# A change to a kernel

A Trainium2 kernel in Tile for eight cores. Each change is traced through the code before it is run; then its result is given, and at the end why.

## The inputs

From the reference program:

~~~python
D_MODEL = 4096
BATCH = 1
SEQ = 256
DEPTH = 1
D_MIX = D_MODEL
MLSTM_WIDTH = D_MIX // 2
MLSTM_HEADS = 4
MLSTM_V_DIM = MLSTM_WIDTH // MLSTM_HEADS
MLSTM_QK_DIM = MLSTM_V_DIM // 2
MLSTM_QK_WIDTH = MLSTM_HEADS * MLSTM_QK_DIM
MLSTM_CHUNK = 64
CONV_WIDTH = 4
NSA_WIDTH = D_MIX - MLSTM_WIDTH
NSA_HEAD_DIM = 128
NSA_HEADS = NSA_WIDTH // NSA_HEAD_DIM
NSA_KV_GROUPS = 4
NSA_HPG = NSA_HEADS // NSA_KV_GROUPS
NSA_KV_WIDTH = NSA_KV_GROUPS * NSA_HEAD_DIM
CMP_BLOCK = 32
CMP_STRIDE = 16
SLC_BLOCK = 64
SLC_TOP_N = 16
WINDOW = 512
QUERY_BLOCK = 64
FORCE_BONUS = 1000.0
REL_BUCKETS = 32
REL_MAX_EXACT = REL_BUCKETS // 2
REL_MAX_DISTANCE = 1024
RMS_EPS = 1e-6
NEG_LOGIT = -1e30
SPLIT_SIZES = (
    MLSTM_QK_WIDTH, MLSTM_QK_WIDTH, MLSTM_WIDTH, MLSTM_WIDTH, MLSTM_WIDTH,
    MLSTM_HEADS, MLSTM_HEADS,
    NSA_WIDTH,
    NSA_KV_WIDTH, NSA_KV_WIDTH,
    NSA_KV_WIDTH, NSA_KV_WIDTH,
    NSA_KV_WIDTH, NSA_KV_WIDTH,
    3 * NSA_HEADS,
    NSA_WIDTH,
)
def setup_float32(seed: int = 0) -> dict:
    key = jax.random.key(0)
    ks = jax.random.split(key, 16)
    nrm = jax.random.normal
    f32 = jnp.float32
    return {
        "x": nrm(ks[0], (BATCH, SEQ, D_MODEL), f32),
        "norm_gain": 1.0 + 0.02 * nrm(ks[1], (D_MODEL,), f32),
        "w_in": nrm(ks[2], (D_MODEL, IN_COLS), f32) * D_MODEL ** -0.5,
        "w_conv": nrm(ks[3], (CONV_WIDTH, 2 * MLSTM_QK_WIDTH), f32) * CONV_WIDTH ** -0.5,
        "b_igate": 0.1 * nrm(ks[4], (MLSTM_HEADS,), f32),
        "b_fgate": 3.0 + 0.5 * nrm(ks[5], (MLSTM_HEADS,), f32),
        "mlstm_norm_gain": 1.0 + 0.02 * nrm(ks[6], (MLSTM_WIDTH,), f32),
        "cmp_k_pos": 0.1 * nrm(ks[7], (CMP_BLOCK, NSA_HEAD_DIM), f32),
        "cmp_k_w1": nrm(ks[8], (CMP_BLOCK, NSA_HEAD_DIM, NSA_HEAD_DIM), f32) * (CMP_BLOCK * NSA_HEAD_DIM) ** -0.5,
        "cmp_k_w2": nrm(ks[9], (NSA_HEAD_DIM, NSA_HEAD_DIM), f32) * NSA_HEAD_DIM ** -0.5,
        "cmp_v_pos": 0.1 * nrm(ks[10], (CMP_BLOCK, NSA_HEAD_DIM), f32),
        "cmp_v_w1": nrm(ks[11], (CMP_BLOCK, NSA_HEAD_DIM, NSA_HEAD_DIM), f32) * (CMP_BLOCK * NSA_HEAD_DIM) ** -0.5,
        "cmp_v_w2": nrm(ks[12], (NSA_HEAD_DIM, NSA_HEAD_DIM), f32) * NSA_HEAD_DIM ** -0.5,
        "rel_bias": 0.5 * nrm(ks[13], (REL_BUCKETS, NSA_HEADS), f32),
        "w_out": nrm(ks[14], (D_MIX, D_MODEL), f32) * D_MIX ** -0.5,
        "final_norm_gain": 1.0 + 0.02 * nrm(ks[15], (D_MODEL,), f32),
    }
def setup_float32(seed=0):
    import zlib
    import numpy as np
    out = dict(_drawn_inputs(seed))
    spreads = {}
    factors = {'norm_gain': 3.787,
     'b_igate': 8.0,
     'mlstm_norm_gain': 7.184,
     'cmp_k_pos': 8.0,
     'cmp_k_w1': 2.716,
     'cmp_k_w2': 2.771,
     'cmp_v_pos': 5.289,
     'final_norm_gain': 2.826}
    for name, (base, spread) in spreads.items():
        noise = np.random.default_rng([zlib.crc32(name.encode()), seed]).standard_normal(out[name].shape)
        drawn = base * np.exp(spread * noise) if base else spread * noise
        out[name] = jnp.asarray(drawn.astype(out[name].dtype))
    for name, factor in factors.items():
        out[name] = (out[name] * factor).astype(out[name].dtype)
    return out
def setup_inputs():
    return {k: jnp.asarray(v).astype(jnp.bfloat16) for k, v in setup_float32(0).items()}
~~~

## The kernel

This version passes the check below. Parts that the changes do not touch are left out, as marked.

~~~python
import numpy as np
from concourse import bass, mybir
BF = mybir.dt.bfloat16
F32 = mybir.dt.float32
ACTF = mybir.ActivationFunctionType
ALU = mybir.AluOpType
AX = mybir.AxisListType
KT = 32
KG = 4
EPS = 1e-6
NEG = -1e30
C_MQ, C_MK, C_MV, C_MO, C_MZ, C_MG = 0, 1024, 2048, 4096, 6144, 8192
C_AQ, C_CK, C_CV, C_SK, C_SV, C_WK, C_WV = 8200, 10248, 10760, 11272, 11784, 12296, 12808
C_AG, C_AZ = 13320, 13368
# ... lines 15 to 49 left out
    return np.ascontiguousarray(a).astype(ml_dtypes.bfloat16)
def kernel(tc, ins, outs):
    nc = tc.nc
# ... lines 53 to 58 stand in the diff
    cb_d = nc.inline_tensor(_bf16(_bf16_consts()), name="cbf")
    cf_d = nc.inline_tensor(_f32_consts(), name="cf32")
    oh_np, mk_np = _onehot()
# ... lines 62 to 66 left out
    cp = tc.sbuf_pool(name="cp", bufs=1)
    sp = tc.sbuf_pool(name="sp", bufs=2)
    accp = tc.psum_pool(name="acc", bufs=5)
    wkp = tc.psum_pool(name="wk", bufs=3)
    dp = tc.tile_pool(name="dp", bufs=1, space=bass.MemoryType.DRAM)
    def ps_acc(name):
        return acc.tile([128, 512], F32, name=name, tag="acc")
    def ps_wk(name, dt=F32):
        n = 512 if dt == F32 else 1024
# ... lines 76 to 93 stand in the diff
        grow = cpool.tile([32, 128], BF, name="grow")
        nc.gpsimd.dma_start(out=cb[:], in_=cb_d[:, :])
        nc.gpsimd.dma_start(out=grow[:], in_=ins["norm_gain"][:].rearrange("(j p) -> j p", p=128))
        onesf = cpool.tile([128, 128], F32, name="onesf")
        nc.vector.memset(onesf[:], 1.0)
        mhalf = cpool.tile([128, 2], F32, name="mhalf")
        nc.vector.memset(mhalf[:], -0.5)
        gps = ps_wk("gps", BF)
        nc.tensor.transpose(gps[:, 0:32], grow[:], ident[0:32, 0:32])
        gainT = cpool.tile([128, 32], F32, name="gainT")
        nc.vector.tensor_copy(out=gainT[:], in_=gps[:, 0:32])
        xr = cpool.tile([128, 2, 4096], BF, name="xr", tag="big16")
        xg = cpool.tile([128, KT, 256], BF, name="xg")
        ssq = cpool.tile([128, 2, KG], F32, name="ssq")
        def xload(kg):
            nc.sync.dma_start(
                out=xr[:, :, kg * 1024:(kg + 1) * 1024],
                in_=x[0, :, kg * 1024:(kg + 1) * 1024].rearrange("(i p) n -> p i n", p=128))
        def xpiece(kg):
            for half in range(2):
                tp = ps_wk("xtp", BF)
                for jj in range(4):
                    k = kg * 8 + half * 4 + jj
                    for i in range(2):
                        nc.tensor.transpose(tp[:, jj * 256 + i * 128:jj * 256 + (i + 1) * 128], xr[:, i, k * 128:(k + 1) * 128], ident)
                for jj in range(4):
                    k = kg * 8 + half * 4 + jj
                    src = tp[:, jj * 256:(jj + 1) * 256]
                    if jj % 2 == 0:
                        nc.vector.tensor_scalar(out=xg[:, k, :], in0=src, scalar1=gainT[:, k:k + 1], scalar2=None, op0=ALU.mult)
                    else:
# ... lines 125 to 131 stand in the diff
        Y0 = cpool.tile([128, 4, 256], F32, name="Y0")
        wz = [cpool.tile([128, 8, 512], BF, name=f"wz{i}") for i in range(KG)]
        RB = cpool.tile([128, 256], F32, name="RB")
        rcol = cpool.tile([128, 2], F32, name="rcol")
        identf = cpool.tile([128, 128], F32, name="identf")
        nc.gpsimd.dma_start(out=identf[:], in_=cf_d[:, 512:640])
        def bcast_rows(col, name):
            dg = spool.tile([128, 2, 128], F32, name="dg" + name, tag="dg")
            for i in range(2):
                nc.vector.tensor_scalar(out=dg[:, i, :], in0=identf[:], scalar1=col[:, i:i + 1], scalar2=None, op0=ALU.mult)
            ps = ps_wk("bc" + name)
            nc.tensor.matmul(ps[:, 0:256], lhsT=onesf[:], rhs=dg[:].rearrange("p a b -> p (a b)"), start=True, stop=True)
            return ps
        def emit_rstd():
            mv = spool.tile([128, 2], F32, name="mv", bufs=1)
            nc.vector.tensor_reduce(out=mv[:], in_=ssq[:], axis=AX.X, op=ALU.add)
            nc.vector.tensor_scalar(out=mv[:], in0=mv[:], scalar1=1.0 / 4096, scalar2=EPS, op0=ALU.mult, op1=ALU.add)
            nc.gpsimd.tensor_tensor(out=rcol[:], in0=mv[:], in1=mhalf[:], op=ALU.pow)
            bps = bcast_rows(rcol, "r")
            nc.vector.tensor_copy(out=RB[:], in_=bps[:, 0:256])
        def cm_mms(ps, wt, kg, cols, first, last, off=0):
            for j in range(8):
                for ci, c in enumerate(cols):
                    p = ps[ci // 2]
                    nc.tensor.matmul(
                        p[:, (ci % 2) * 256:(ci % 2) * 256 + 256],
                        lhsT=wt[:, j, c:c + 128],
                        rhs=xg[:, kg * 8 + j, :],
                        start=(first and j == 0 and ci % 2 == 0),
                        stop=(last and j == 7 and (ci % 2 == 1 or ci == len(cols) - 1)),
                    )
        def z_tile(q, name):
            ps = ps_acc(name)
            for kg in range(KG):
                cm_mms([ps], wz[kg], kg, [q * 128], kg == 0, kg == KG - 1)
            return ps
        yT = cpool.tile([128, 4, 256], BF, name="yT")
        wo4 = [cpool.tile([128, 8, 512], BF, name=f"wout{q}") for q in range(4)]
        xs = cpool.tile([128, 2, 512], BF, name="xs")
        fg = cpool.tile([128, 512], BF, name="fg")
        def load_tail():
            for q in range(4):
# ... lines 174 to 188 stand in the diff
            pen = cf[:, 640:768]
            rows = ap.tile([20, 128], BF, name="rows", bufs=1)
            nc.gpsimd.dma_start(out=rows[0:8, :], in_=ins["w_conv"][:, bass.ds(h * 256, 256)].rearrange("w (a p) -> w a p", p=128))
            nc.gpsimd.dma_start(out=rows[8:16, :], in_=ins["w_conv"][:, bass.ds(h * 256 + 1024, 256)].rearrange("w (a p) -> w a p", p=128))
            nc.gpsimd.dma_start(out=rows[16:20, :], in_=ins["mlstm_norm_gain"][bass.ds(h * 512, 512)].rearrange("(a p) -> a p", p=128))
# ... lines 194 to 208 stand in the diff
                wload(nc.sync, wz[kg][:], h * 512 + C_MZ, 512, kg)
            load_tail()
# ... lines 211 to 227 stand in the diff
                        lt = xg[:, k, i * 128:(i + 1) * 128]
                        nc.tensor.matmul(vps[i][:], lhsT=lt, rhs=wv[kg][:, j, :], start=(k == 0), stop=(k == KT - 1))
# ... lines 230 to 236 stand in the diff
                nc.vector.tensor_scalar(out=gs[:, i, :], in0=gp[:, i * 8:i * 8 + 8], scalar1=rcol[:, i:i + 1], scalar2=None, op0=ALU.mult)
            ic = ap.tile([128, 2], F32, name="ic", bufs=1)
            fc = ap.tile([128, 2], F32, name="fc", bufs=1)
            nc.vector.tensor_tensor(out=ic[:].unsqueeze(2), in0=gs[:, :, bass.ds(h, 1)], in1=bif[:, 0:1].unsqueeze(1).to_broadcast([128, 2, 1]), op=ALU.add)
            nc.vector.tensor_tensor(out=fc[:].unsqueeze(2), in0=gs[:, :, bass.ds(h + 4, 1)], in1=bif[:, 1:2].unsqueeze(1).to_broadcast([128, 2, 1]), op=ALU.add)
            fa = ap.tile([128, 2], F32, name="fa", bufs=1)
            nc.scalar.activation(out=fa[:], in_=fc[:], func=ACTF.Abs)
            nc.scalar.activation(out=fa[:], in_=fa[:], func=ACTF.Exp, scale=-1.0)
            nc.scalar.activation(out=fa[:], in_=fa[:], func=ACTF.Ln, bias=1.0)
            nlf = ap.tile([128, 2], F32, name="nlf", bufs=1)
            nc.vector.scalar_tensor_tensor(out=nlf[:], in0=fc[:], scalar=0.0, in1=fa[:], op0=ALU.min, op1=ALU.subtract)
            nc.vector.tensor_scalar(out=nlf[:], in0=nlf[:], scalar1=-1.0, scalar2=None, op0=ALU.mult)
            ib = ap.tile([128, 2, 128], F32, name="ib", bufs=1)
            nb = ap.tile([128, 2, 128], F32, name="nb", bufs=1)
            for i in range(2):
                nc.vector.tensor_scalar(out=ib[:, i, :], in0=onesf[:], scalar1=ic[:, i:i + 1], scalar2=None, op0=ALU.mult)
                nc.vector.tensor_scalar(out=nb[:, i, :], in0=onesf[:], scalar1=nlf[:, i:i + 1], scalar2=None, op0=ALU.mult)
            aps = ps_wk("aps")
            nc.tensor.matmul(aps[:, 0:256], lhsT=nb[:, 0, :], rhs=U[0], start=True, stop=False)
            nc.tensor.matmul(aps[:, 0:256], lhsT=nb[:, 1, :], rhs=U[1], start=False, stop=False)
# ... lines 257 to 269 left out
            nc.vector.tensor_copy(out=abc[:], in_=aps[:])
# ... lines 271 to 274 left out
            nc.scalar.activation(out=em[:], in_=em[:], func=ACTF.Exp)
            dt = ap.tile([128, 384], F32, name="dt", bufs=1)
            nc.vector.tensor_tensor(out=dt[:, 0:128], in0=M[:, 0:128], in1=pen, op=ALU.add)
            nc.vector.tensor_copy(out=dt[:, 128:256], in_=M[:, 128:256])
            nc.vector.tensor_tensor(out=dt[:, 256:384], in0=M[:, 128:256], in1=pen, op=ALU.add)
            nc.scalar.activation(out=dt[:, 0:256], in_=dt[:, 0:256], func=ACTF.Exp, scale=-1.0, bias=acol[:, 0:1])
            nc.scalar.activation(out=dt[:, 256:384], in_=dt[:, 256:384], func=ACTF.Exp, scale=-1.0, bias=acol[:, 1:2])
# ... lines 282 to 288 stand in the diff
                    r = (0 if ct < 2 else 8) + w * 2 + ct % 2
                    return wcol[:, r:r + 1]
                nc.vector.tensor_scalar(out=cv[:], in0=ci[:, 4:260], scalar1=wc(3), scalar2=None, op0=ALU.mult)
                for w in range(3):
                    nc.vector.scalar_tensor_tensor(out=cv[:], in0=ci[:, w + 1:w + 257], scalar=wc(w), in1=cv[:], op0=ALU.mult, op1=ALU.add)
                th = ap.tile([128, 256], F32, name="cth", tag="cth")
                nc.scalar.activation(out=th[:], in_=cv[:], func=ACTF.Tanh, scale=0.5)
                nc.vector.scalar_tensor_tensor(out=qkT[:, ct, :], in0=th[:], scalar=1.0, in1=cv[:], op0=ALU.add, op1=ALU.mult)
            V = ap.tile([128, 2, 512], BF, name="V", bufs=1)
            for i in range(2):
                nc.scalar.activation(out=V[:, i, :], in_=vps[i][:], func=ACTF.Copy, scale=rcol[:, i:i + 1])
            sT = ps_wk("sT")
# ... lines 301 to 305 left out
            nc.vector.scalar_tensor_tensor(out=pT[:], in0=sT[:, 0:384], scalar=1.0 / 64, in1=dt[:], op0=ALU.mult, op1=ALU.mult)
            onesb = ap.tile([128, 128], BF, name="onesb", bufs=1)
            nc.vector.memset(onesb[:], 1.0)
            qn = ps_wk("qn")
            nc.tensor.matmul(qn[:, 0:256], lhsT=onesb[:], rhs=pT[:, 0:256], start=True, stop=False)
            nc.tensor.matmul(qn[:, 128:256], lhsT=onesb[:], rhs=pT[:, 256:384], start=False, stop=True)
            den = ap.tile([128, 256], F32, name="den", bufs=1)
# ... lines 313 to 319 stand in the diff
                nc.tensor.matmul(nps[:, 128:256], lhsT=V[:, 1, q * 128:(q + 1) * 128], rhs=pT[:, 256:384], start=False, stop=True)
                nc.scalar.activation(out=num[:, q, :], in_=nps[:, 0:256], func=ACTF.Copy)
            op_ = [ps_acc("o0"), ps_acc("o1")]
            for kg in range(KG):
                cm_mms(op_, wo[kg], kg, [0, 128, 256, 384], kg == 0, kg == KG - 1)
            u2 = num
            sqb = ap.tile([128, 4, 256], BF, name="sqb", bufs=1)
            rr = ps_wk("rr")
            for q in range(4):
                os_ = ap.tile([128, 256], F32, name="os", tag="zs")
                nc.vector.tensor_tensor(out=os_[:], in0=op_[q // 2][:, (q % 2) * 256:(q % 2) * 256 + 256], in1=RB[:], op=ALU.mult)
                th = ap.tile([128, 256], F32, name="oth", tag="zth")
                nc.scalar.activation(out=th[:], in_=os_[:], func=ACTF.Tanh, scale=0.5)
                nc.vector.scalar_tensor_tensor(out=u2[:, q, :], in0=th[:], scalar=1.0, in1=num[:, q, :], op0=ALU.add, op1=ALU.mult)
                nc.scalar.activation(out=sqb[:, q, :], in_=u2[:, q, :], func=ACTF.Square)
                nc.tensor.matmul(rr[:, 0:256], lhsT=onesb[:], rhs=sqb[:, q, :], start=(q == 0), stop=(q == 3))
            vr = ap.tile([128, 256], F32, name="vr", bufs=1)
            nc.vector.scalar_tensor_tensor(out=vr[:], in0=rr[:, 0:256], scalar=1.0 / 512, in1=den[:], op0=ALU.mult, op1=ALU.add)
# ... lines 338 to 353 stand in the diff
            bm = ap.tile([4, 1024], BF, name="bm", bufs=1)
# ... lines 355 to 388 stand in the diff
                    bps = ps_wk("bvp")
                    nc.tensor.matmul(bps[0:4, :], lhsT=rbias[:], rhs=oh[:, i * 512:(i + 1) * 512], start=True, stop=True)
                    nc.vector.tensor_tensor(out=bv[:, i * 512:(i + 1) * 512], in0=bps[0:4, :], in1=bm[:, i * 512:(i + 1) * 512], op=ALU.add)
                bvd = dpool.tile([4, 1024], BF, name="bvd")
                nc.gpsimd.dma_start(out=bvd[:], in_=bv[:])
# ... lines 394 to 438 stand in the diff
            def score(u):
                b, i, hds = units[u]
                nh = len(hds)
                w = 512 // nh
# ... lines 443 to 449 stand in the diff
                P = ap.tile([128, 512], BF, name="P", tag="P", bufs=3)
                sm = ap.tile([128, 4], F32, name="sm", tag="sm", bufs=4)
                for n, hd in enumerate(hds):
                    nc.scalar.activation(out=P[:, n * w:(n + 1) * w], in_=S[:, n * w:(n + 1) * w], func=ACTF.Exp, bias=nm[:, n:n + 1], accum_out=sm[:, n:n + 1])
                nc.vector.reciprocal(out=sm[:, 0:nh], in_=sm[:, 0:nh])
                nc.vector.tensor_tensor(out=sm[:, 0:nh], in0=sm[:, 0:nh], in1=ggv[:, i, hds[0]:hds[0] + nh, 1 + b], op=ALU.mult)
                for n, hd in enumerate(hds):
                    nc.vector.tensor_scalar(out=P[:, n * w:(n + 1) * w], in0=P[:, n * w:(n + 1) * w], scalar1=sm[:, n:n + 1], scalar2=None, op0=ALU.mult)
                Ps[u] = P
            def turn(u):
# ... lines 460 to 462 left out
                P = Ps.pop(u)
                tp = ps_wk("tp", BF)
                for n, hd in enumerate(hds):
                    for s in range(i + 1):
                        c = (s * nh + n) * 128
                        nc.tensor.transpose(tp[:, c:c + 128], P[:, n * w + s * 128:n * w + s * 128 + 128], ident)
                for s in range(i + 1):
# ... lines 470 to 494 stand in the diff
            def hidden(i):
                hp = ps_wk("hp")
                for l in range(32):
                    nc.tensor.matmul(hp[:, 0:15], lhsT=w1[i][:, l, :], rhs=cpTs[i][:, l, :], start=(l == 0), stop=(l == 31))
                hth = ap.tile([128, 15], F32, name="hth", tag="hth")
                nc.scalar.activation(out=hth[:], in_=hp[:, 0:15], func=ACTF.Tanh, scale=0.5)
                nc.vector.tensor_scalar(out=hth[:], in0=hth[:], scalar1=0.5, scalar2=0.5, op0=ALU.mult, op1=ALU.add)
                ht = ap.tile([128, 15], BF, name="ht", tag="ht")
                nc.vector.tensor_tensor(out=ht[:], in0=hp[:, 0:15], in1=hth[:], op=ALU.mult)
                hT[i] = ht
            kcT = ap.tile([128, 15], BF, name="kcT", bufs=1)
            vc = ap.tile([15, 128], BF, name="vc", bufs=1)
            def second(i):
                kvp = ps_wk("kvp")
                if i == 0:
                    nc.tensor.matmul(kvp[:, 0:15], lhsT=w2[:, 0, :], rhs=hT[0][:], start=True, stop=True)
                    nc.vector.tensor_copy(out=kcT[:], in_=kvp[:, 0:15])
                else:
                    nc.tensor.matmul(kvp[0:15, 0:128], lhsT=hT[1][:], rhs=w2[:, 1, :], start=True, stop=True)
                    nc.vector.tensor_copy(out=vc[:], in_=kvp[0:15, 0:128])
            Pcb = ap.tile([128, 8, 16], BF, name="Pcb", bufs=1)
            def cscore():
                Sc = ps_wk("Sc")
                for i in range(2):
                    for hd in range(4):
                        o = Sc[:, (i * 4 + hd) * 16:(i * 4 + hd) * 16 + 15]
                        nc.tensor.matmul(o, lhsT=QT[:, hd, i * 128:(i + 1) * 128], rhs=kcT[:], start=True, stop=False)
                        nc.tensor.matmul(o, lhsT=Bc[:, hd, i * 128:(i + 1) * 128], rhs=jrev[0:15, 113:128], start=False, stop=True)
                Scv = Sc[:, 0:128].rearrange("p (a n) -> p a n", n=16)[:, :, 0:15]
                cm = ap.tile([128, 8], F32, name="cm", bufs=1)
                nc.vector.tensor_reduce(out=cm[:], in_=Scv, axis=AX.X, op=ALU.max)
                Pc = ap.tile([128, 8, 16], F32, name="Pc", bufs=1)
                nc.vector.tensor_tensor(out=Pc[:, :, 0:15], in0=Scv, in1=cm[:].unsqueeze(2).to_broadcast([128, 8, 15]), op=ALU.subtract)
                nc.scalar.activation(out=Pc[:, :, 0:15], in_=Pc[:, :, 0:15], func=ACTF.Exp)
                cs = ap.tile([128, 8], F32, name="cs", bufs=1)
                nc.vector.tensor_reduce(out=cs[:], in_=Pc[:, :, 0:15], axis=AX.X, op=ALU.add)
                nc.vector.reciprocal(out=cs[:], in_=cs[:])
                for i in range(2):
                    nc.vector.scalar_tensor_tensor(out=cs[:, i * 4:i * 4 + 4], in0=cs[:, i * 4:i * 4 + 4], scalar=tm[:, i:i + 1], in1=ggv[:, i, :, 0], op0=ALU.mult, op1=ALU.mult)
                nc.vector.tensor_tensor(out=Pcb[:, :, 0:15], in0=Pc[:, :, 0:15], in1=cs[:].unsqueeze(2).to_broadcast([128, 8, 15]), op=ALU.mult)
            PcT = ap.tile([15, 8, 128], BF, name="PcT", bufs=1)
            def cturn():
                ctp = ps_wk("ctp", BF)
                for a in range(8):
                    nc.tensor.transpose(ctp[0:15, a * 128:(a + 1) * 128], Pcb[:, a, 0:15], ident)
                nc.vector.tensor_copy(out=PcT[:], in_=ctp[0:15, :].rearrange("p (a t) -> p a t", a=8))
            def values(hp2):
                ops = ps_acc("ops")
                for n in range(2):
                    hd = hp2 * 2 + n
                    for i in range(2):
                        o = ops[:, n * 256 + i * 128:n * 256 + (i + 1) * 128]
                        first = True
                        for b in range(2):
                            for s in range(i + 1):
                                nc.tensor.matmul(o, lhsT=Vt[:, s, b, :], rhs=PT[:, b, i + s, hd, :], start=first, stop=False)
# ... lines 551 to 603 stand in the diff
            fin = [fpool.tile([128, 8, 258], F32, name=f"fin{i}") for i in range(2)]
            fps = [None, None]
            with tc.collective(replica_groups=[list(range(8))], shared_outs=[every[:]], sems=3) as cc:
                s01, s2, s3 = cc.sems
# ... lines 608 to 614 stand in the diff
            def out_mms(i, q):
                for r in range(8):
# ... lines 617 to 623 left out
            with tc.collective(replica_groups=[list(range(8))], shared_outs=[fin[0][:], fin[1][:]], sems=2) as cc:
              for i, s in ((0, cc.sems[0]), (1, cc.sems[1])):
                  yo = fpool.tile([128, 512], F32, name=f"yo{i}")
                  nc.vector.tensor_tensor(out=yo[:], in0=fps[i][:], in1=xs[:, i, :], op=ALU.add)
                  junk = fpool.tile([128, 512], F32, name=f"junk{i}")
                  sq = fpool.tile([128, 1], F32, name=f"fsq{i}")
                  nc.scalar.activation(out=junk[:], in_=yo[:], func=ACTF.Square, accum_out=sq[:])
                  nc.vector.tensor_tensor(out=pay[:, i, 0:256].bitcast(BF), in0=yo[:], in1=fg[:], op=ALU.mult)
                  nc.vector.tensor_copy(out=pay[:, i, 256:257], in_=sq[:])
                  nc.vector.memset(pay[:, i, 257:258], 0.0)
                  cc.remote_dma_broadcast_einops(fin[i][:], pay[:, i, :], remote_sem=s, repeat="R p f -> S p R f")
                  cc.wait_inc(s, 16, acquire=[fin[i][:]])
# ... lines 636 to 647 left out
~~~

## The check

Each version is built for the chip and then run in the instruction-level simulator with its race detector on. The run must end, and the outputs must be finite and agree with the reference within bounds. A version can fail by a data race, a semaphore race, a deadlock, NaN or inf, wrong values, a read of memory that it has not written, or a refusal by the build. The simulator fills memory that was never written with NaN and refuses most reads of bytes that still belong to an earlier tile. Tile gives a tile its slot at its first write; tiles of one tag take their slots in the order in which the code first writes them, while other ready work may be reordered; a deadlock over slots is found when the kernel is built.

## Change 1, to the kernel above

~~~diff
--- before.py
+++ after.py
@@ -53,6 +53,8 @@
     pid = nc.partition_id()
     role = pid % 2
     h = pid // 2
+    hodd = h % 2
+    hhi = pid // 4
     x = ins["x"]
     w_in = ins["w_in"]
     out = outs[0]
@@ -76,18 +78,14 @@
         return wk.tile([128, n], dt, name=name, tag="wk")
     with cp as cpool, sp as spool, accp as acc, wkp as wk, dp as dpool:
         def wtile(pool, name):
-            return pool.tile([128, 8, 512], BF, name=name, tag="w", bufs=6)
+            return pool.tile([128, 8, 512], BF, name=name, tag="w", bufs=4)
         def wload(eng, dst, col, n, kg, a=0, b=8):
             r = kg * 1024
             eng.dma_start(
                 out=dst[:, a:b, :],
                 in_=w_in[r + a * 128:r + b * 128, bass.ds(col, n)].rearrange("(j p) n -> p j n", p=128),
             )
-        def wsteps():
-            for kg, a, b in ((0, 0, 4), (0, 4, 8), (1, 0, 4), (1, 4, 8), (2, 0, 8), (3, 0, 8)):
-                if kg < 2 and a == 4:
-                    xload(kg + 2)
-                yield nc.sync, kg, a, b
+        STEPS = ((0, 0, 4), (0, 4, 8), (1, 0, 4), (1, 4, 8), (2, 0, 8), (3, 0, 8))
         cb = cpool.tile([128, 256], BF, name="cb")
         ident = cb[:, 0:128]
         jrev = cb[:, 128:256]
@@ -125,7 +123,7 @@
                         nc.scalar.activation(out=xg[:, k, :], in_=src, func=ACTF.Copy, scale=gainT[:, k:k + 1])
         def xsq(kg):
             for i in range(2):
-                sq = spool.tile([128, 1024], BF, name="sq", tag="sq")
+                sq = spool.tile([128, 1024], BF, name="sq", tag="sq", bufs=1)
                 nc.scalar.activation(out=sq[:], in_=xr[:, i, kg * 1024:(kg + 1) * 1024], func=ACTF.Square, accum_out=ssq[:, i, kg:kg + 1])
         xload(0)
         xload(1)
@@ -174,15 +172,30 @@
                 nc.sync.dma_start(out=wo4[q][:], in_=ins["w_out"][:, :].rearrange("(b q p) n -> p q b n", q=4, p=128)[:, q, :, :])
             nc.sync.dma_start(out=xs[:], in_=x[0, :, bass.ds(pid * 512, 512)].rearrange("(i p) n -> p i n", p=128))
             nc.sync.dma_start(out=fg[:], in_=ins["final_norm_gain"][bass.ds(pid * 512, 512)].partition_broadcast(128))
-        def z_gate(q, ps):
+        G = cpool.tile([128, 4, 256], F32, name="G")
+        pk = cpool.tile([128, 8, 512], BF, name="pk")
+        nc.gpsimd.memset(pk[:], 0.0)
+        rcv = cpool.tile([128, 8, 512], BF, name="rcv")
+        def z_pre(q, ps):
             zs = spool.tile([128, 256], F32, name="zs", tag="zs")
             nc.vector.tensor_tensor(out=zs[:], in0=ps[:, 0:256], in1=RB[:], op=ALU.mult)
             th = spool.tile([128, 256], F32, name="zth", tag="zth")
             nc.scalar.activation(out=th[:], in_=zs[:], func=ACTF.Tanh, scale=0.5)
-            g = spool.tile([128, 256], F32, name="zg", tag="zg")
-            nc.vector.scalar_tensor_tensor(out=g[:], in0=th[:], scalar=1.0, in1=zs[:], op0=ALU.add, op1=ALU.mult)
-            nc.vector.tensor_tensor(out=yT[:, q, :], in0=g[:], in1=Y0[:, q, :], op=ALU.mult)
+            nc.vector.scalar_tensor_tensor(out=G[:, q, :], in0=th[:], scalar=1.0, in1=zs[:], op0=ALU.add, op1=ALU.mult)
+        def z_fin(q):
+            nc.vector.tensor_tensor(out=yT[:, q, :], in0=G[:, q, :], in1=Y0[:, q, :], op=ALU.mult)
+        vcs = cpool.tile([128, 2], F32, name="vcs")
+        wcol = cpool.tile([128, 20], F32, name="wcol")
+        QT = cpool.tile([128, 4, 256], BF, name="QT")
+        gg = cpool.tile([128, 2, 12], F32, name="gg")
+        Bt = cpool.tile([128, 4, 256], BF, name="Bt")
+        Bc = cpool.tile([15, 4, 256], BF, name="Bc")
+        tm = cpool.tile([128, 2], F32, name="tm")
+        w2 = cpool.tile([128, 2, 128], BF, name="w2")
+        posT = cpool.tile([128, 2, 32], F32, name="posT")
         def mlstm_arm(ap):
+            wg = ap.tile([128, KT, 8], BF, name="wg", bufs=1)
+            nc.gpsimd.dma_start(out=wg[:], in_=w_in[:, C_MG:C_MG + 8].rearrange("(j p) n -> p j n", p=128))
             cf = ap.tile([128, 768], F32, name="cf", bufs=1)
             nc.gpsimd.dma_start(out=cf[:], in_=cf_d[:, :])
             U = [cf[:, 0:256], cf[:, 256:512]]
@@ -194,15 +207,16 @@
             bif = ap.tile([128, 2], BF, name="bif", bufs=1)
             nc.gpsimd.dma_start(out=bif[:, 0:1], in_=ins["b_igate"][bass.ds(h, 1)].partition_broadcast(128))
             nc.gpsimd.dma_start(out=bif[:, 1:2], in_=ins["b_fgate"][bass.ds(h, 1)].partition_broadcast(128))
-            wg = ap.tile([128, KT, 8], BF, name="wg", bufs=1)
-            nc.gpsimd.dma_start(out=wg[:], in_=w_in[:, C_MG:C_MG + 8].rearrange("(j p) n -> p j n", p=128))
             wqk = [wtile(ap, f"wqk{i}") for i in range(KG)]
             wv = [wtile(ap, f"wv{i}") for i in range(KG)]
-            for eng, kg, a, b in wsteps():
-                wload(eng, wqk[kg][:, :, 0:256], h * 256 + C_MQ, 256, kg, a, b)
-                wload(eng, wqk[kg][:, :, 256:512], h * 256 + C_MK, 256, kg, a, b)
-                wload(eng, wv[kg][:], h * 512 + C_MV, 512, kg, a, b)
             wo = [wtile(ap, f"wo{i}") for i in range(KG)]
+            for kg, a, b in STEPS:
+                wload(nc.sync, wqk[kg][:, :, 0:256], h * 256 + C_MQ, 256, kg, a, b)
+                wload(nc.sync, wqk[kg][:, :, 256:512], h * 256 + C_MK, 256, kg, a, b)
+                if kg < 2 and a == 0:
+                    xload(kg + 2)
+            for kg in range(KG):
+                wload(nc.sync, wv[kg][:], h * 512 + C_MV, 512, kg)
             for kg in range(KG):
                 wload(nc.sync, wo[kg][:], h * 512 + C_MO, 512, kg)
             for kg in range(KG):
@@ -211,17 +225,15 @@
             qk = [ps_acc("qk0"), ps_acc("qk1")]
             vps = [ps_acc("v0"), ps_acc("v1")]
             gp = ps_acc("gp")
-            for kg in range(KG):
-                if kg == 0:
-                    xpiece(0)
+            xpiece(0)
+            for kg in range(KG):
                 if kg < 3:
                     xpiece(kg + 1)
-                    if kg == 2:
-                        for g in range(KG):
-                            xsq(g)
-                else:
+                xsq(kg)
+                cm_mms(qk, wqk[kg], kg, [0, 128, 256, 384], kg == 0, kg == KG - 1)
+            for kg in range(KG):
+                if kg == 1:
                     emit_rstd()
-                cm_mms(qk, wqk[kg], kg, [0, 128, 256, 384], kg == 0, kg == KG - 1)
                 for j in range(8):
                     k = kg * 8 + j
                     for i in range(2):
@@ -230,7 +242,6 @@
                         nc.tensor.matmul(gp[:, i * 8:i * 8 + 8], lhsT=lt, rhs=wg[:, k, :], start=(k == 0 and i == 0), stop=(k == KT - 1 and i == 1))
             rps = ps_wk("rps", BF)
             nc.tensor.transpose(rps[:, 0:20], rows[:], ident[0:20, 0:20])
-            wcol = ap.tile([128, 20], F32, name="wcol", bufs=1)
             nc.vector.tensor_copy(out=wcol[:], in_=rps[:, 0:20])
             gs = ap.tile([128, 2, 8], F32, name="gs", bufs=1)
             for i in range(2):
@@ -282,7 +293,7 @@
             qkT = ap.tile([128, 4, 256], BF, name="qkT", bufs=1)
             for ct in range(4):
                 ci = ap.tile([128, 260], F32, name="ci", tag="ci")
-                nc.gpsimd.memset(ci[:, 0:4], 0.0)
+                nc.vector.memset(ci[:, 0:4], 0.0)
                 nc.vector.tensor_tensor(out=ci[:, 4:260], in0=qk[ct // 2][:, (ct % 2) * 256:(ct % 2) * 256 + 256], in1=RB[:], op=ALU.mult)
                 cv = ap.tile([128, 256], F32, name="cv", tag="cv")
                 def wc(w):
@@ -313,7 +324,7 @@
             nc.scalar.activation(out=den[:], in_=qn[:, 0:256], func=ACTF.Abs)
             nc.vector.tensor_tensor(out=den[:], in0=den[:], in1=em[:], op=ALU.max)
             nc.vector.scalar_tensor_tensor(out=den[:], in0=den[:], scalar=4.0 * EPS, in1=den[:], op0=ALU.mult, op1=ALU.mult)
-            num = ap.tile([128, 4, 256], F32, name="num", bufs=1)
+            num = Y0
             for q in range(4):
                 nps = ps_wk("nps")
                 nc.tensor.matmul(nps[:, 0:256], lhsT=V[:, 0, q * 128:(q + 1) * 128], rhs=pT[:, 0:256], start=True, stop=False)
@@ -338,16 +349,18 @@
             vc = ps_wk("vc")
             for i in range(2):
                 nc.tensor.matmul(vc[:, i:i + 1], lhsT=vr[0:1, i * 128:(i + 1) * 128], rhs=onesf[0:1, 0:1], start=(i == 0), stop=(i == 1))
-            vcs = ap.tile([128, 2], F32, name="vcs", bufs=1)
             nc.vector.tensor_copy(out=vcs[:], in_=vc[:, 0:2])
+            for q in range(2):
+                z_pre(q, z_tile(q, "mz"))
+        def mlstm_end(ap):
             r2 = ap.tile([128, 2], F32, name="r2", bufs=1)
             nc.gpsimd.tensor_tensor(out=r2[:], in0=vcs[:], in1=mhalf[:], op=ALU.pow)
             nc.gpsimd.tensor_scalar(out=r2[:], in0=r2[:], scalar1=0.5, scalar2=None, op0=ALU.mult)
             bps = bcast_rows(r2, "m")
             for q in range(4):
-                nc.vector.scalar_tensor_tensor(out=Y0[:, q, :], in0=u2[:, q, :], scalar=wcol[:, 16 + q:17 + q], in1=bps[:, 0:256], op0=ALU.mult, op1=ALU.mult)
-            for q in range(2):
-                z_gate(q, z_tile(q, "mz"))
+                nc.vector.scalar_tensor_tensor(out=Y0[:, q, :], in0=Y0[:, q, :], scalar=wcol[:, 16 + q:17 + q], in1=bps[:, 0:256], op0=ALU.mult, op1=ALU.mult)
+                if q < 2:
+                    z_fin(q)
         def nsa_arm(ap):
             oh = ap.tile([32, 1024], BF, name="oh", bufs=1)
             nc.gpsimd.dma_start(out=oh[:], in_=oh_d[:, :])
@@ -355,34 +368,25 @@
             nc.gpsimd.dma_start(out=bm[:], in_=mk_d[:, :])
             rbias = ap.tile([32, 4], BF, name="rbias", bufs=1)
             nc.gpsimd.dma_start(out=rbias[:], in_=ins["rel_bias"][:, bass.ds(h * 4, 4)])
-            tm = ap.tile([128, 2], F32, name="tm", bufs=1)
             nc.gpsimd.dma_start(out=tm[:], in_=tm_d[:, :])
-            wg = ap.tile([128, KT, 12], BF, name="wg", bufs=1)
-            nc.gpsimd.dma_start(out=wg[:], in_=w_in[:, bass.ds(h * 12 + C_AG, 12)].rearrange("(j p) n -> p j n", p=128))
-            wq = [wtile(ap, f"wq{i}") for i in range(KG)]
-            wkv = [wtile(ap, f"wkv{i}") for i in range(KG)]
-            for eng, kg, a, b in wsteps():
-                wload(eng, wq[kg][:], h * 512 + C_AQ, 512, kg, a, b)
-                for i, c in enumerate((C_SK, C_WK, C_SV, C_WV)):
-                    wload(eng, wkv[kg][:, :, i * 128:(i + 1) * 128], h * 128 + c, 128, kg, a, b)
-            wcp = [ap.tile([128, 2, 8, 256], BF, name=f"wc{i}", tag="w", bufs=6) for i in range(2)]
-            wc = [wcp[kg // 2][:, kg % 2, :, :] for kg in range(KG)]
-            for kg in range(KG):
-                for i, c in enumerate((C_CK, C_CV)):
-                    wload(nc.sync, wc[kg][:, :, i * 128:(i + 1) * 128], h * 128 + c, 128, kg)
-            w2 = ap.tile([128, 2, 128], BF, name="w2", bufs=1)
             pos = ap.tile([32, 2, 128], BF, name="pos", bufs=1)
             for i, nme in enumerate(("k", "v")):
                 nc.gpsimd.dma_start(out=w2[:, i, :], in_=ins[f"cmp_{nme}_w2"][:, :])
                 nc.gpsimd.dma_start(out=pos[:, i, :], in_=ins[f"cmp_{nme}_pos"][:, :])
+            wg = ap.tile([128, KT, 12], BF, name="wg", bufs=1)
+            wa = [wtile(ap, f"wa{i}") for i in range(KG)]
+            wbp = [ap.tile([128, 2, 8, 256], BF, name=f"wb{i}", tag="w", bufs=4) for i in range(2)]
+            wb = [wbp[kg // 2][:, kg % 2, :, :] for kg in range(KG)]
+            wq = [wtile(ap, f"wq{i}") for i in range(KG)]
+            for kg, a, b in STEPS:
+                wload(nc.sync, wa[kg][:], h * 768 + hodd * 256 + C_CK, 512, kg, a, b)
+                wload(nc.sync, wb[kg], h * 768 - hodd * 512 + (C_CK + 512), 256, kg, a, b)
+                if kg < 2 and a == 0:
+                    xload(kg + 2)
+            for kg in range(KG):
+                wload(nc.sync, wq[kg][:], h * 512 + C_AQ, 512, kg)
             for kg in range(KG):
                 wload(nc.sync, wz[kg][:], h * 512 + C_AZ, 512, kg)
-            w1 = [ap.tile([128, 32, 128], BF, name=f"w1{i}", tag="w", bufs=6) for i in range(2)]
-            for i, nme in enumerate(("cmp_k_w1", "cmp_v_w1")):
-                nc.sync.dma_start(out=w1[i][:], in_=ins[nme][:, :, :].rearrange("l d e -> d l e"))
-            load_tail()
-            Bt = ap.tile([128, 4, 256], BF, name="Bt", bufs=1)
-            Bc = ap.tile([15, 4, 256], BF, name="Bc", bufs=1)
             def bias_tables():
                 bv = ap.tile([4, 1024], BF, name="bv", bufs=1)
                 for i in range(2):
@@ -394,45 +398,60 @@
                 ba = bvd[:]
                 nc.gpsimd.dma_start(out=Bt[:], in_=bass.AP(ba.tensor, ba.offset + 512, [[1, 128], [1024, 4], [1, 256]]))
                 nc.gpsimd.dma_start(out=Bc[:], in_=bass.AP(ba.tensor, ba.offset, [[16, 15], [1024, 4], [1, 256]]))
-            qps = [ps_acc("q0"), ps_acc("q1")]
-            kps = [ps_acc("kk")]
-            vps = ps_acc("vv")
-            gp = ps_acc("gp")
-            for kg in range(KG):
-                if kg == 0:
-                    xpiece(0)
+            aps = [ps_acc("a0"), ps_acc("a1"), ps_acc("a2")]
+            xpiece(0)
+            for kg in range(KG):
                 if kg < 3:
                     xpiece(kg + 1)
-                    if kg == 2:
-                        for g in range(KG):
-                            xsq(g)
                 else:
                     emit_rstd()
+                xsq(kg)
+                cm_mms(aps[0:2], wa[kg], kg, [0, 128, 256, 384], kg == 0, kg == KG - 1)
+                cm_mms(aps[2:3], wb[kg], kg, [0, 128], kg == 0, kg == KG - 1)
+            for ci in range(4):
+                nc.vector.tensor_tensor(out=pk[:, 2 * ci + 1, 0:256], in0=aps[ci // 2][:, (ci % 2) * 256:(ci % 2) * 256 + 256], in1=RB[:], op=ALU.mult)
+            for ci in range(2):
+                for g in (ci, ci + 2):
+                    nc.vector.tensor_tensor(out=pk[:, 2 * g + 1, 256:512], in0=aps[2][:, ci * 256:ci * 256 + 256], in1=RB[:], op=ALU.mult)
+            nc.gpsimd.dma_start(out=wg[:], in_=w_in[:, bass.ds(h * 12 + C_AG, 12)].rearrange("(j p) n -> p j n", p=128))
+            bias_tables()
+            pps = ps_wk("pps", BF)
+            for i in range(2):
+                nc.tensor.transpose(pps[:, i * 32:(i + 1) * 32], pos[:, i, :], ident[0:32, 0:32])
+            nc.vector.tensor_copy(out=posT[:], in_=pps[:, 0:64].rearrange("p (a b) -> p a b", a=2))
+            qps = [ps_acc("q0"), ps_acc("q1")]
+            for kg in range(KG):
                 cm_mms(qps, wq[kg], kg, [0, 128, 256, 384], kg == 0, kg == KG - 1)
-                cm_mms(kps, wkv[kg], kg, [0, 128], kg == 0, kg == KG - 1)
-                if kg == 1:
-                    bias_tables()
-                for j in range(8):
-                    k = kg * 8 + j
-                    for i in range(2):
-                        lt = xg[:, k, i * 128:(i + 1) * 128]
-                        nc.tensor.matmul(vps[:, i * 256:(i + 1) * 256], lhsT=lt, rhs=wkv[kg][:, j, 256:512], start=(k == 0 and i == 0), stop=(k == KT - 1 and i == 1))
-                        nc.tensor.matmul(gp[:, i * 12:i * 12 + 12], lhsT=lt, rhs=wg[:, k, :], start=(k == 0 and i == 0), stop=(k == KT - 1 and i == 1))
+            for hd in range(4):
+                nc.vector.scalar_tensor_tensor(out=QT[:, hd, :], in0=qps[hd // 2][:, (hd % 2) * 256:(hd % 2) * 256 + 256], scalar=128.0 ** -0.5, in1=RB[:], op0=ALU.mult, op1=ALU.mult)
+            gp = ps_acc("gp")
+            for k in range(KT):
+                for i in range(2):
+                    nc.tensor.matmul(gp[:, i * 12:i * 12 + 12], lhsT=xg[:, k, i * 128:(i + 1) * 128], rhs=wg[:, k, :], start=(k == 0 and i == 0), stop=(k == KT - 1 and i == 1))
             rhalf = ap.tile([128, 2], F32, name="rhalf", bufs=1)
             nc.vector.tensor_scalar(out=rhalf[:], in0=rcol[:], scalar1=0.5, scalar2=None, op0=ALU.mult)
-            QT = ap.tile([128, 4, 256], BF, name="QT", bufs=1)
-            KTt = ap.tile([128, 2, 256], BF, name="KTt", bufs=1)
+            for i in range(2):
+                nc.scalar.activation(out=gg[:, i, :], in_=gp[:, i * 12:i * 12 + 12], func=ACTF.Tanh, scale=rhalf[:, i:i + 1])
+            nc.vector.tensor_scalar(out=gg[:], in0=gg[:], scalar1=1.0, scalar2=None, op0=ALU.add)
+        def nsa_end(ap):
+            w1 = [ap.tile([128, 32, 128], BF, name=f"w1{i}", bufs=1) for i in range(2)]
+            for i, nme in enumerate(("cmp_k_w1", "cmp_v_w1")):
+                nc.sync.dma_start(out=w1[i][:], in_=ins[nme][:, :, :].rearrange("l d e -> d l e"))
+            load_tail()
+            ggv = gg[:].rearrange("p i (h b) -> p i h b", b=3)
+            wkT = ap.tile([128, 256], BF, name="wkT", bufs=1)
+            nc.vector.tensor_copy(out=wkT[:].unsqueeze(1), in_=rcv[:, bass.ds(hhi * 2 + 5, 1), 256:512])
+            cvT = ap.tile([128, 256], BF, name="cvT", bufs=1)
+            nc.vector.tensor_copy(out=cvT[:].unsqueeze(1), in_=rcv[:, bass.ds(hhi * 2 + 1, 1), 256:512])
+            KTt = [rcv[:, 3, 0:256], wkT[:]]
+            cts = [rcv[:, 1, 0:256], cvT[:]]
             Vt = ap.tile([128, 2, 2, 128], BF, name="Vt", bufs=1)
-            gg = ap.tile([128, 2, 12], F32, name="gg", bufs=1)
-            for b in range(2):
-                nc.vector.tensor_tensor(out=KTt[:, b, :], in0=kps[0][:, b * 256:(b + 1) * 256], in1=RB[:], op=ALU.mult)
-            for hd in range(4):
-                nc.vector.scalar_tensor_tensor(out=QT[:, hd, :], in0=qps[hd // 2][:, (hd % 2) * 256:(hd % 2) * 256 + 256], scalar=128.0 ** -0.5, in1=RB[:], op0=ALU.mult, op1=ALU.mult)
-            for i in range(2):
-                nc.scalar.activation(out=gg[:, i, :], in_=gp[:, i * 12:i * 12 + 12], func=ACTF.Tanh, scale=rhalf[:, i:i + 1])
-                nc.scalar.activation(out=Vt[:, i, :, :].rearrange("p a b -> p (a b)"), in_=vps[:, i * 256:(i + 1) * 256], func=ACTF.Copy, scale=rcol[:, i:i + 1])
-            nc.vector.tensor_scalar(out=gg[:], in0=gg[:], scalar1=1.0, scalar2=None, op0=ALU.add)
-            ggv = gg[:].rearrange("p i (h b) -> p i h b", b=3)
+            def vturn():
+                vp = ps_wk("vp", BF)
+                for i in range(2):
+                    for b, sl in ((0, 5), (1, 7)):
+                        nc.tensor.transpose(vp[:, (i * 2 + b) * 128:(i * 2 + b + 1) * 128], rcv[:, sl, i * 128:(i + 1) * 128], ident)
+                nc.vector.tensor_copy(out=Vt[:].rearrange("p a b d -> p (a b d)"), in_=vp[:, 0:512])
             PT = ap.tile([128, 2, 3, 4, 128], BF, name="PT", bufs=1)
             units = [(b, i, hds) for b in range(2) for i, hds in ((0, (0, 1, 2, 3)), (1, (0, 1)), (1, (2, 3)))]
             Ps = {}
@@ -443,7 +462,7 @@
                 S = ps_acc("S")
                 for n, hd in enumerate(hds):
                     o = S[:, n * w:(n + 1) * w]
-                    nc.tensor.matmul(o, lhsT=QT[:, hd, i * 128:(i + 1) * 128], rhs=KTt[:, b, 0:w], start=True, stop=False)
+                    nc.tensor.matmul(o, lhsT=QT[:, hd, i * 128:(i + 1) * 128], rhs=KTt[b][:, 0:w], start=True, stop=False)
                     nc.tensor.matmul(o, lhsT=jrev, rhs=Bt[:, hd, 256 - w:256], start=False, stop=True)
                 nm = ap.tile([128, 4], F32, name="nm", tag="nm", bufs=4)
                 nc.vector.tensor_reduce(out=nm[:, 0:nh], in_=S[:].rearrange("p (h s) -> p h s", h=nh), axis=AX.X, op=ALU.max, negate=True)
@@ -470,25 +489,17 @@
                     nc.vector.tensor_copy(
                         out=PT[:, b, i + s, hds[0]:hds[0] + nh, :],
                         in_=tp[:, s * nh * 128:(s + 1) * nh * 128].rearrange("p (h t) -> p h t", h=nh))
-            cps = [ps_acc("cc")]
-            def cpart(kg):
-                cm_mms(cps, wc[kg], kg, [0, 128], kg == 0, kg == KG - 1)
             zps = {}
             def zpart(q, kg):
                 if kg == 0:
                     zps[q] = ps_acc("az")
                 cm_mms([zps[q]], wz[kg], kg, [q * 128], kg == 0, kg == KG - 1)
-                if kg == KG - 1:
-                    pass
             hT = [None, None]
-            posT = ap.tile([128, 2, 32], F32, name="posT", bufs=1)
             cpTs = []
             def blocks():
                 for i in range(2):
-                    cT = ap.tile([128, 256], F32, name="cT", tag="cT")
-                    nc.vector.tensor_tensor(out=cT[:], in0=cps[0][:, i * 256:(i + 1) * 256], in1=RB[:], op=ALU.mult)
                     cpT = ap.tile([128, 32, 15], BF, name="cpT", tag="cpT")
-                    ca = cT[:]
+                    ca = cts[i]
                     win = bass.AP(ca.tensor, ca.offset, [list(ca.ap[0]), [1, 32], [16, 15]])
                     nc.vector.tensor_tensor(out=cpT[:], in0=win, in1=posT[:, i, :].unsqueeze(2).to_broadcast([128, 32, 15]), op=ALU.add)
                     cpTs.append(cpT)
@@ -551,53 +562,59 @@
                                 first = False
                         nc.tensor.matmul(o, lhsT=vc[:], rhs=PcT[:, i * 4 + hd, :], start=False, stop=True)
                 nc.scalar.activation(out=Y0[:, hp2 * 2:hp2 * 2 + 2, :], in_=ops[:].rearrange("p (a t) -> p a t", a=2), func=ACTF.Copy, scale=0.25)
-            pps = ps_wk("pps", BF)
-            for i in range(2):
-                nc.tensor.transpose(pps[:, i * 32:(i + 1) * 32], pos[:, i, :], ident[0:32, 0:32])
-            nc.vector.tensor_copy(out=posT[:], in_=pps[:, 0:64].rearrange("p (a b) -> p a b", a=2))
-            cpart(0)
-            cpart(1)
+            blocks()
+            vturn()
             score(0)
-            cpart(2)
+            zpart(0, 0)
             score(1)
-            cpart(3)
-            blocks()
+            zpart(0, 1)
             score(2)
-            zpart(0, 0)
+            hidden(0)
             turn(0)
             score(3)
-            zpart(0, 1)
-            hidden(0)
+            hidden(1)
             turn(1)
+            second(0)
             score(4)
-            hidden(1)
-            second(0)
+            zpart(0, 2)
+            second(1)
             turn(2)
+            cscore()
             score(5)
-            second(1)
-            cscore()
-            zpart(0, 2)
+            zpart(0, 3)
             turn(3)
-            zpart(0, 3)
+            zpart(1, 0)
             turn(4)
-            zpart(1, 0)
+            zpart(1, 1)
             cturn()
-            zpart(1, 1)
             turn(5)
             zpart(1, 2)
             values(0)
             values(1)
             zpart(1, 3)
             for q in range(2):
-                z_gate(q, zps[q])
+                z_pre(q, zps[q])
+                z_fin(q)
+        MS = {mybir.EngineType.SP}
+        MP = {mybir.EngineType.SP, mybir.EngineType.PE}
         with tc.If(role == 0) as cmp:
             with tc.sbuf_pool(name="apm", bufs=2) as ap:
-                with tc.manual_schedule(engines={mybir.EngineType.SP}):
+                with tc.manual_schedule(engines=MS):
                     mlstm_arm(ap)
         with cmp.Else():
             with tc.sbuf_pool(name="apn", bufs=2) as ap:
-                with tc.manual_schedule(engines={mybir.EngineType.SP, mybir.EngineType.PE}):
+                with tc.manual_schedule(engines=MP):
                     nsa_arm(ap)
+        with tc.collective(replica_groups=[list(range(8))], shared_outs=[rcv[:]], sems=1) as cc:
+            inc = cc.remote_dma_broadcast_einops(rcv[:], pk[:], remote_sem=cc.sems[0], rearrange="R P S F -> S P R F")
+            cc.wait_inc(cc.sems[0], inc, acquire=[rcv[:]])
+        with tc.If(role == 0) as cmp:
+            with tc.sbuf_pool(name="apm2", bufs=2, reuse_waits="tile") as ap:
+                mlstm_end(ap)
+        with cmp.Else():
+            with tc.sbuf_pool(name="apn2", bufs=2, reuse_waits="tile") as ap:
+                with tc.manual_schedule(engines=MP):
+                    nsa_end(ap)
         with tc.sbuf_pool(name="fp", bufs=1, reuse_waits="tile") as fpool:
             every = cpool.tile([128, 4, 8, 256], BF, name="every", tag="big16")
             pay = cpool.tile([128, 2, 258], F32, name="pay")
@@ -608,7 +625,8 @@
                 cc.remote_dma_broadcast_einops(every[:, 0:2, :, :], yT[:, 0:2, :], remote_sem=s01, repeat="R p q f -> S p q R f")
                 cc.wait_inc(s01, 16, acquire=[every[:, 0:2, :, :]])
                 for q, s in ((2, s2), (3, s3)):
-                    z_gate(q, z_tile(q, f"z{q}"))
+                    z_pre(q, z_tile(q, f"z{q}"))
+                    z_fin(q)
                     cc.remote_dma_broadcast_einops(every[:, q, :, :], yT[:, q, :], remote_sem=s, repeat="R p f -> S p R f")
                     cc.wait_inc(s, 16, acquire=[every[:, q, :, :]])
             fps = [ps_acc("f0"), ps_acc("f1")]
~~~

### Trace

1. The diff in order, without judgement.
 - `hodd`, `hhi` are added from `h` and `pid`.
 - Tag "w" goes from `bufs=6` to `bufs=4`; `wsteps` becomes `STEPS`.
 - Tag "sq" goes to one slot.
 - `z_gate` splits into `z_pre` (writes `G`) and `z_fin` (writes `yT`). `pk` and `rcv` [128, 8, 512] BF are added, and `pk` is zeroed. `vcs`, `wcol`, `QT`, `gg`, `Bt`, `Bc`, `tm`, `w2`, `posT` move to `cpool`.
 - `mlstm_arm`: load order, the place of `xsq` and `emit_rstd`, and `num = Y0`. The tail moves to `mlstm_end`.
 - `nsa_arm`: projections by column block into three "acc" banks, packed into `pk`; then queries and gates. `xsq` moves.
 - `nsa_end`: reads `rcv`, scores, compresses, `z_pre`/`z_fin`.
 - A one-semaphore collective sends `pk` to `rcv`; two more If arms follow.

2. Slots of tag "w" in `nsa_arm`. `wbp[0]` serves kg 0 and 1, `wbp[1]` serves kg 2 and 3. First writes on the SP queue run wa0, wbp0, wa1, wa2, which fill 4 slots. Does wbp1 as the fifth wait for ever? It needs wa0 free, after the kg = 0 matmuls. PE order is xpiece(0), xpiece(1), then `cm_mms(aps[0:2], wa[0], ...)`; these need xload(0) and xload(1), issued earlier, and step (0,0,4), also earlier. Then wa3 needs a slot of kg = 1, whose PE predecessor xpiece(2) needs xload(2), issued at step (0,0,4). xpiece(3) needs xload(3), issued at (1,0,4), before (2,0,8). wq0 to wq3 take the slots of kg 1 to 3. No cycle.

3. The same tag in `mlstm_arm`: wqk0 to wqk3 fill 4 slots, both xloads are issued among them, then each wv waits for one wqk and each wo for one wv. qk matmuls come first in the code and do not need wv. This closes.

4. "acc" banks in `nsa_arm`: a0, a1, a2, q0, q1 take 5; "gp" is the sixth and waits for a0, read by the two `pk` products for ci = 0 and 1. Those need `RB`, whose matmul stands in `emit_rstd`, ahead of the queries in PE order. No cycle there. In the mlstm arm qk0, qk1, v0, v1, gp make 5 and o0 waits for qk0, read in the conv loop. Closed too.

5. Column arithmetic. h = 0: wa at 10248 is CK, wb at 10760 is CV groups 0 and 1. h = 1: 768 + 256 + 10248 = 11272 is SK; wb 768 - 512 + 10760 = 11016 is CV 2 and 3. h = 2: 11784 is SV, wb 12296 is WK 0 and 1. h = 3: 12808 is WV, wb 12552 is WK 2 and 3. Receivers read slot 1 for CK, 3 for SK, 5 and 7 for V, `hhi * 2 + 1` for CV and `hhi * 2 + 5` for WK. For g = 3, hhi = 1 gives slots 3 and 7, and the sender wrote ci = 1 to g = 1 and 3. The indices agree.

6. Who writes `ssq`, and when is it read? `ssq` is [128, 2, 4]. Its only printed writer is `accum_out=ssq[:, i, kg:kg + 1]` in `xsq`; its reader is `tensor_reduce(out=mv[:], in_=ssq[:], axis=AX.X, op=ALU.add)` in `emit_rstd`, over all four columns.
 In `mlstm_arm` the first loop calls `xsq(kg)` for kg 0 to 3, and `emit_rstd()` stands in the second loop at kg == 1. All four columns are written first.
 In the old `nsa_arm`, all four `xsq(g)` ran at kg == 2 and `emit_rstd()` at kg == 3, which was sound.

7. The new `nsa_arm` loop by hand.
 - kg = 0: xpiece(1), then `xsq(0)` writes column 0, then matmuls.
 - kg = 1: xpiece(2), `xsq(1)` writes column 1.
 - kg = 2: xpiece(3), `xsq(2)` writes column 2.
 - kg = 3: the branch `else: emit_rstd()` runs, and only after it comes `xsq(kg)`, that is `xsq(3)`.
 So the reduce is traced with column 3 unwritten on this core. Could the scheduler move `xsq(3)` ahead? Dependencies follow the traced order: the write to `ssq[:, i, 3:4]` overlaps an earlier read, so it must come after that read. Could another writer have filled column 3? The If arm writes it only on cores with `role == 0`; an odd core skips that arm. The allocation line shows no memset, and nothing printed between it and the arms writes `ssq`. The suspicion stands: on every odd core, on every schedule, the reduce reads 8 bytes a partition that nothing wrote.

8. What follows. Those bytes hold the simulator's NaN; `mv`, `rcol` and `RB` would become NaN, as would every `pk` product. Then `rcv` would carry it on. The read itself precedes all of that. Tile sees a write to `ssq` traced in the first arm, so nothing in the code makes the build object.

9. Remaining places, briefly.
 - The collective: `pk` is memset on Pool and filled on odd cores by DVE; `rcv` is acquired by `wait_inc` before either end arm.
 - `num = Y0`: `mlstm_end` updates `Y0` in place per q, the same element read and written, then `z_fin` for q < 2. `G` for q 0 and 1 is written by `z_pre` in the earlier arm.
 - PSUM operands: each `pk` product takes one PSUM input and `RB` in SBUF; the Trainium skill's PSUM page allows VectorE one tensor input from PSUM. `ci` memset moves from Pool to DVE, on SBUF, legal.
 - `vturn` transposes `rcv` bf16 into a bf16 PSUM tile with unit step and even runs, which the same page lists as landing in place.
 - Space: tag "w" gives back 16 KiB in the arm and `num` 4 KiB, "sq" 2 KiB, against 20 KiB for `G`, `pk`, `rcv` and the moved small tiles; the total cannot be formed from the printed lines.

10. Weighing. No deadlock, index fault or illegal operand was found. The one certain fault is `emit_rstd()` standing before `xsq(3)` in the new `nsa_arm`: a read of never-written bytes of `ssq`, on every schedule and on four of eight cores, ahead of any output. The forecast is a failure by reading unwritten memory.

Verdict before the run: it reads memory that it has not written, or goes out of bounds (chance of passing: 4 in 100).

### Result

The version read memory that it had not written, or went out of bounds.

~~~text
concourse.bass_interp.WorkerFailure: Worker process crashed during simulation: 2 (exit code 1), 4 (exit code 1), 6 (exit code 1), 8 (exit code 1)
Worker 2 raised RuntimeError: Attempt to read data for sbuf tensor ssq_129 (id: 13) accessed memory that's partially uninitialized
(The other workers' errors are in this exception's `raised`, and on stderr.)
~~~

## Trying a fix

Steps 6 and 7 already found this fault. The message's `ssq_129`, "partially uninitialized", is the tile whose column 3 is unwritten there; crashed workers 2, 4, 6 and 8 match the four odd cores if workers are counted from one. `mlstm_arm` does not repeat the slip.

~~~diff
--- before.py
+++ after.py
@@ -404,7 +404,7 @@
                 if kg < 3:
                     xpiece(kg + 1)
-                else:
+                xsq(kg)
+                if kg == KG - 1:
                     emit_rstd()
-                xsq(kg)
                 cm_mms(aps[0:2], wa[kg], kg, [0, 128, 256, 384], kg == 0, kg == KG - 1)
                 cm_mms(aps[2:3], wb[kg], kg, [0, 128], kg == 0, kg == KG - 1)
~~~

With the patch `xsq(3)` is traced before `emit_rstd()`, so the reduce waits for all four columns of `ssq`. The broadcast matmul still precedes the kg = 3 matmuls on PE, and its new dependency needs only `xload(3)`, issued at step (1, 0, 4), so no cycle arises. No tile or slot is added. The remaining risk is a fault hidden in the exchange or in `nsa_end`, which odd cores had not reached; steps 5 and 9 found none there. Chance of passing: 84 in 100.

The patched version passed the check.

The run confirms that with `xsq(kg)` ahead of `emit_rstd()` the check passes; the patched version was not run on a chip. The patch cures the fault: the reduce now waits for the square that it needs, and the change stays whole. "needs only `xload(3)`" is too narrow: `xsq(3)` also waits for the single "sq" slot, and so for the earlier squares and their loads, which are issued before.

## Why change 1 failed

The rule comes from the message and the stated check: a `tensor_reduce` that reads bytes that nothing has written is refused, whatever is written there later in traced order. Before the change the four squares were all traced one trip ahead of the reduce.

A chip would be harmed: by the code's order the sum of squares takes whatever those bytes held, so `rcol` and `RB`, and all that they scale, are wrong.

The trace in hindsight. The forecast was right, by the real cause. Steps 6 and 7 decided it, and both hold; the 8 bytes a partition recount as 2 rows of one fp32.

Two steps are loose. In step 2 the kg = 0 matmuls run over all eight j, so they also need step (0, 4, 8), which is issued before `wbp1` as well. In step 9 the 20 KiB is `G`, `pk` and `rcv` alone; the moved tiles come on top.

Step 5's column offsets recount: 11016, 12296 and 12552 fit the constants. Step 9 left the space total open; the patched version, which differs only in the order of `xsq(kg)` and `emit_rstd()`, settles that it fits and that the slot orders of steps 2 to 4 build. Step 7 rested on no unseen writer of `ssq` standing in the left-out lines, which the message confirms.

To carry over. When a loop is restructured so that a reduction over all columns of a statistics tile is called inside it, run by hand the trip that calls it and check that the writer of every column that it reads, the last one included, stands before the reduction, in each arm separately.
